# A change to a kernel

A Trainium2 kernel in raw Bass. Each change is traced through the code before it is run; then its result is given, and at the end why.

## The inputs

From the reference program:

~~~python
D_MODEL = 1024
BATCH = 1
SEQ = 512
DEPTH = 2
DEC_BATCH = 8
DEC_SEQ = 8
PAST_LEN = 4096
PAGE_SIZE = 128
N_META = 16
RET_HEADS = 4
RET_DK = 256
RET_DV = 512
RET_QK = RET_HEADS * RET_DK
RET_V = RET_HEADS * RET_DV
CHUNK = 128
ROPE_BASE = 10000.0
LRU_WIDTH = 1536
LRU_BLOCKS = 16
LRU_BLOCK = LRU_WIDTH // LRU_BLOCKS
CONV_W = 4
LRU_C = 8.0
EPS = 1e-6
SPLIT_IDX = (RET_QK,
             2 * RET_QK,
             2 * RET_QK + RET_V,
             2 * RET_QK + 2 * RET_V,
             2 * RET_QK + 2 * RET_V + LRU_WIDTH,
             2 * RET_QK + 2 * RET_V + 2 * LRU_WIDTH,
             2 * RET_QK + 2 * RET_V + 2 * LRU_WIDTH + D_MODEL)
IN_COLS = 2 * RET_QK + 2 * RET_V + 2 * LRU_WIDTH + 2 * D_MODEL
kernel_name = "hybrid_retention_rglru_meta_step"
_drawn_inputs = setup_inputs
def setup_inputs(seed: int = 0) -> dict:
    key = jax.random.key(seed)
    ks = jax.random.split(key, 24)
    f32 = jnp.float32
    a0 = jax.random.uniform(ks[12], (DEPTH, LRU_WIDTH), f32, 0.9, 0.999)
    return {
        "x_prompt": jax.random.normal(ks[0], (BATCH, SEQ, D_MODEL), f32),
        "x_sample": jax.random.normal(ks[1], (DEC_BATCH, DEC_SEQ, D_MODEL), f32),
        "state_ret": 0.3 * jax.random.normal(ks[2], (DEPTH, DEC_BATCH, RET_HEADS, RET_DK, RET_DV), f32),
        "state_conv": jax.random.normal(ks[3], (DEPTH, DEC_BATCH, CONV_W - 1, LRU_WIDTH), f32),
        "state_rglru": 0.5 * jax.random.normal(ks[4], (DEPTH, DEC_BATCH, LRU_WIDTH), f32),
        "meta_tokens": jax.random.normal(ks[5], (N_META, D_MODEL), f32),
        "ln_gain": 1.0 + 0.02 * jax.random.normal(ks[6], (DEPTH, D_MODEL), f32),
        "w_in": jax.random.normal(ks[7], (DEPTH, D_MODEL, IN_COLS), f32) * D_MODEL ** -0.5,
        "conv_w": jax.random.normal(ks[8], (DEPTH, CONV_W, LRU_WIDTH), f32) * CONV_W ** -0.5,
        "conv_b": 0.01 * jax.random.normal(ks[9], (DEPTH, LRU_WIDTH), f32),
        "w_r": jax.random.normal(ks[10], (DEPTH, LRU_BLOCKS, LRU_BLOCK, LRU_BLOCK), f32) * LRU_BLOCK ** -0.5,
        "b_r": 0.01 * jax.random.normal(ks[11], (DEPTH, LRU_WIDTH), f32),
        "w_i": jax.random.normal(ks[13], (DEPTH, LRU_BLOCKS, LRU_BLOCK, LRU_BLOCK), f32) * LRU_BLOCK ** -0.5,
        "b_i": 0.01 * jax.random.normal(ks[14], (DEPTH, LRU_WIDTH), f32),
        "lru_lambda": jnp.log(a0) - jnp.log1p(-a0),
        "gn_gain": 1.0 + 0.02 * jax.random.normal(ks[15], (DEPTH, RET_V), f32),
        "w_a": jax.random.normal(ks[16], (DEPTH, RET_V, D_MODEL), f32) * RET_V ** -0.5,
        "w_b": jax.random.normal(ks[17], (DEPTH, LRU_WIDTH, D_MODEL), f32) * LRU_WIDTH ** -0.5,
        "w_o": jax.random.normal(ks[18], (DEPTH, D_MODEL, D_MODEL), f32) * D_MODEL ** -0.5,
        "final_gain": 1.0 + 0.02 * jax.random.normal(ks[19], (D_MODEL,), f32),
    }
def setup_inputs(seed=0):
    import zlib
    import numpy as np
    out = dict(_drawn_inputs(seed))
    spreads = {}
    factors = {'b_r': 23.056, 'b_i': 8.0, 'gn_gain': 6.314, 'final_gain': 8.029}
    for name, (base, spread) in spreads.items():
        noise = np.random.default_rng([zlib.crc32(name.encode()), seed]).standard_normal(out[name].shape)
        drawn = base * np.exp(spread * noise) if base else spread * noise
        out[name] = __import__('jax').numpy.asarray(drawn.astype(out[name].dtype))
    for name, factor in factors.items():
        out[name] = (out[name] * factor).astype(out[name].dtype)
    return out
~~~

## The kernel

This version passes the check below. Parts that the changes do not touch are left out, as marked.

~~~python
import concourse.bass as bass
from concourse import mybir
from contextlib import ExitStack
import numpy as np
D_MODEL, DEPTH, SEQ, N_META = 1024, 2, 512, 16
DEC_BATCH, DEC_SEQ, PAST_LEN = 8, 8, 4096
HEADS, DK, DV = 4, 256, 512
LRU, LRU_BLOCK, CONV_W, LRU_C = 1536, 96, 4, 8.0
EPS, ROPE_BASE = 1e-6, 10000.0
P = 128
TP = N_META + SEQ
TS = DEC_BATCH * DEC_SEQ
T = TP + TS
HALF = T // 2
HALVES = ((0, HALF), (HALF, T))
KT = D_MODEL // P
LT = LRU // P
GROUPS = 4
TB = 5
TAIL = T - 4 * P
TAILP = TP - 4 * P
BLK = [P, P, P, P, TAIL]
RING = 4
AHEAD = 3
S_RING = 4
PAIRS = ((0, 0), (0, 1), (1, 0), (1, 1), (1, 2), (2, 1), (2, 2))
GATE_ROWS = (((0, 0, 96),), ((0, 96, 128), (1, 0, 64)), ((1, 64, 128), (2, 0, 32)), ((2, 0, 128),))
GATE_RECTS = ((1, 0, 96, 128, 96, 128), (1, 2, 96, 128, 0, 64), (1, 1, 0, 64, 96, 128), (1, 3, 0, 64, 0, 64),
              (2, 3, 64, 128, 64, 128), (2, 5, 64, 128, 0, 32), (2, 4, 0, 32, 64, 128), (2, 6, 0, 32, 0, 32),
              (0, 0, 0, 128, 0, 128), (3, 6, 0, 128, 0, 128))
SCORE_JOBS = (((0, 0, 256, 0),), ((1, 0, P, 0), (2, 0, P, P)), ((3, 0, P, 0), (4, 0, TAIL, P)))
INNER = (((0, 0),), ((0, P), (1, 2 * P)), ((2, 3 * P),), ((3, 4 * P),))
STAGES = ((0, 1), (2,), (3,))
LATE = 2 * P
KEY_BLOCKS = ((0, 1), (2, 3), (4,))
STACK = 4
QUAD = 32
PAIRED = 2
GROWS = 4
GREW = 2 * PAIRED + 2 * STACK
ORDER = (0, 2, 5, 7, 1, 3, 4, 6)
RAW = 4
VALUE_ORDER = (4, 0, 1, 2, 3)
LOADS = ((0, 1), (1, 2), (2, 4), (4, 6), (6, 8))
WARM = 10
def cut(l):
    first = N_META if l == DEPTH - 1 else 0
    return ((first, (first + T) // 2), ((first + T) // 2, T))
def cut_of_norm(n):
    return HALVES if n < DEPTH else cut(DEPTH - 1)
def pieces(l):
    (a, b), (_, c) = cut(l)
    return ((0, slice(a, 4 * P)), (1, slice(a, 4 * P)), (2, slice(a, 4 * P)), (3, slice(a, b)),
            (slice(0, 3), slice(4 * P, c)), (3, slice(b, c)))
PARTS = len(pieces(0))
SC_TAIL = 5 * P
SC_W = SC_TAIL + P
ROWS = 32
XPAD = TP + 3 + DEC_BATCH * (DEC_SEQ + 3)
C_COS, C_SIN = 0, T
C_D4 = 2 * T
C_KD = C_D4 + HEADS * TAIL
C_GQ = C_KD + HEADS * TB
C_G8 = C_GQ + HEADS * DEC_SEQ
C_ID = C_G8 + HEADS
C_W = C_ID + P
L_LN, L_GN = 0, KT
L_CW = L_GN + HEADS * 4
L_CB = L_CW + LT * CONV_W
L_BR = L_CB + LT
L_BI = L_BR + LT
L_LAM = L_BI + LT
L_CST = L_LAM + LT
L_H0 = L_CST + LT * DEC_BATCH * 3
L_W = L_H0 + LT * DEC_BATCH
SEQS = 1 + DEC_BATCH
def constants():
# ... lines 78 to 81 left out
    pos = np.concatenate([np.arange(TP), np.tile(PAST_LEN + np.arange(DEC_SEQ), DEC_BATCH)]).astype(np.float32)
# ... lines 83 to 87 left out
    scale = DK ** -0.5
# ... lines 89 to 106 left out
class Phase:
    def __init__(self, before, passes, units, jobs):
        ring = [name for name, _ in jobs if name[0] != "apart"]
        self.passes, self.units, self.count = passes, units, len(ring)
        self.job0, self.unit0, self.full0 = before
# ... lines 112 to 122 left out
        self.after = (self.job0 + passes * len(ring), self.unit0 + passes * units, self.full0 + passes * full)
def halves(name, ends):
    return [((name, 0), 0), ((name, 1), ends)]
def phases():
# ... lines 127 to 145 left out
    for g in range(2):
        def apart(which):
            return [(("apart", g, which, gate, n), 0) for gate in range(2) for n in range(2)]
        for t in range(5):
# ... lines 150 to 159 left out
    at = (0, 0, 0)
    for name, passes, units, jobs in (("R", HEADS, 16, r), ("L", 2, 12, l), ("GA", 2, 4, four), ("GB", 2, 4, four),
                                      ("B", 1, 12, b), ("O", 2, 4, four)):
        out[name] = Phase(at, passes, units, jobs)
        at = out[name].after
    return out, at
PH, (JOBS_LAYER, UNITS_LAYER, FULL_LAYER) = phases()
UNITS = DEPTH * UNITS_LAYER
def trunk(nc, x_in, w_units, gate_w, packs, final_gain, consts, decay, state_ret,
          y_out, ret_p, ret_s, conv_out, h_out):
    f32, f32r = mybir.dt.float32, mybir.dt.float32r
    ALU, ACT = mybir.AluOpType, mybir.ActivationFunctionType
    MUL, ADD, SUB = ALU.mult, ALU.add, ALU.subtract
    ds = bass.ds
    ctx = ExitStack()
    with ctx:
        top = [nc.sbuf_base]
        def keep(name, shape, dt=f32):
            at = (top[0] + 31) // 32 * 32
            top[0] = at + int(np.prod(shape[1:])) * 4
            return nc.alloc_sbuf_tensor_at(name, shape, dt, offset=at)
        def alias(name, of_offset, shape, dt=f32):
            return nc.alloc_sbuf_tensor_at(name, shape, dt, offset=of_offset)
        xn_hi, xn_lo = keep("xn_hi", [P, KT, T], f32r), keep("xn_lo", [P, KT, T], f32r)
        w_hi = keep("w_hi", [P, RING, 1024], f32r)
        top[0] = (top[0] + 31) // 32 * 32
        w_raw = alias("w_raw", top[0], [P, RING, 1024])
        w_lo = keep("w_lo", [P, RING, 1024], f32r)
        acc = keep("acc", [P, KT, T])
        cst = keep("cst", [P, C_W])
# ... lines 190 to 203 left out
        def place(plan, start):
            at, out = start, {}
            for name, shape, dt in plan:
                at = (at + 31) // 32 * 32
                out[name] = (at, nc.alloc_sbuf_tensor_at(name, shape, dt, offset=at))
                at += int(np.prod(shape[1:])) * 4
            assert at <= nc.sbuf_usable_end, (at, nc.sbuf_usable_end)
            return out
        R = place([("qk", [P, 4, T], f32), ("qk_hi", [P, 4, T], f32r), ("vo", [P, TB * 512], f32),
# ... lines 213 to 252 left out
        def zl_of(g, t):
            return ob[:, LT - 1, :] if (g, t) == (1, 2) else zl[:, t, :]
# ... lines 255 to 266 left out
        trig = alias("trig", R["sc"][0], [P, 2, T])
        rstd = alias("rstd", nc.sbuf_usable_end // 32 * 32 - T * 4, [P, T])
        assert R["S"][0] + S_RING * 2 * DV * 4 <= nc.sbuf_usable_end // 32 * 32 - T * 4
        assert 2 * T <= 2 * SC_W
        xnf = alias("xnf", R["zz"][0] + 2 * T * 4, [P, 2, T])
        rot_k = alias("rot_k", R["kst"][0], [P, 2, T])
        assert R["kst"][0] + 2 * T * 4 <= R["kst3"][0]
        yT = alias("yT", Lr["xpad"][0], [P, KT, T])
        cos, sin = cst[:, C_COS:C_COS + T], cst[:, C_SIN:C_SIN + T]
        ident = cst[:, C_ID:C_ID + P]
        x_scr = nc.dram_tensor("x_scr", [DEPTH - 1, P, KT * T], f32, kind="Internal").ap()
        k_scr = nc.dram_tensor("k_scr", [TAIL // 8, STACK, 8, DK], f32, kind="Internal").ap()
        v_scr = nc.dram_tensor("v_scr", [TAIL // 8, STACK, 8, DV], f32, kind="Internal").ap()
        pair = [ctx.enter_context(nc.psum_tensor(f"bank{i}", [P, 2 * 512], f32)) for i in range(RING // 2)]
        pair += [ctx.enter_context(nc.psum_tensor(n, [P, 2 * 512], f32)) for n in ("sums", "last")]
        bank = [pair[i // 2][:, i % 2 * 512:i % 2 * 512 + 512] for i in range(RING)]
        sums = [pair[2][:, 0:512], pair[2][:, 512:1024]]
        v_last, o_last = pair[3][:, 0:512], pair[3][:, 512:1024]
        grown = sums + [v_last, o_last]
        def first_grown(c, i):
            return grown[i] if i < PAIRED else psum_of("R", ("grown", c, i - PAIRED))
        kt_bank = [sums[0], sums[1], sums[0]]
        def sem(name):
            return ctx.enter_context(nc.semaphore(name))
        unit_in = [sem(f"unit_in{i}") for i in range(RING)]
        unit_hi, unit_lo, unit_done = sem("unit_hi"), sem("unit_lo"), sem("unit_done")
        psum_full = sem("psum_full")
        bank_free = [sem(f"bank_free{i}") for i in range(RING)]
        const_in, trig_in, ones_ready, x_ready, x_stored, x_again = (sem(n) for n in (
            "const_in", "trig_in", "ones_ready", "x_ready", "x_stored", "x_again"))
        gain_in = sem("gain_in")
        xgh_ready, xg_ready = sem("xgh_ready"), sem("xg_ready")
        x_init = [sem(f"x_init{i}") for i in range(len(LOADS))]
        first_in, first_hi_ready, first_lo_ready, eps_ready = (sem(n) for n in (
            "first_in", "first_hi_ready", "first_lo_ready", "eps_ready"))
        sq_ready, sqs_ready, sum_ready, std_ready, xnf_ready, xnh_ready, xn_ready = (sem(n) for n in (
            "sq_ready", "sqs_ready", "sum_ready", "std_ready", "xnf_ready", "xnh_ready", "xn_ready"))
        lam_ready, lamexp_ready, par_ready = sem("lam_ready"), sem("lamexp_ready"), sem("par_ready")
        oapl_ready = sem("oapl_ready")
        qz_clear = sem("qz_clear")
        lp_in, dec_in, qk_ready = sem("lp_in"), sem("dec_in"), sem("qk_ready")
        qkh_ready, qkl_ready, kt_full, kt_free, kt_ready, kth_ready = (sem(n) for n in (
            "qkh_ready", "qkl_ready", "kt_full", "kt_free", "kt_ready", "kth_ready"))
        vth_ready, scm_ready, sch_ready, zero_ready, rest_ready, scr_in, st_in = (sem(n) for n in (
            "vth_ready", "scm_ready", "sch_ready", "zero_ready", "rest_ready", "scr_in", "st_in"))
        vscr_in = sem("vscr_in")
        v_tail_full, v_tail_ready = sem("v_tail_full"), sem("v_tail_ready")
        zt_ready, ktok_ready, vtok_ready, sc_ready = (sem(n) for n in (
            "zt_ready", "ktok_ready", "vtok_ready", "sc_ready"))
        oraw_ready, o_last_full, var_ready, rsd_ready, on_ready = (sem(n) for n in (
            "oraw_ready", "o_last_full", "var_ready", "rsd_ready", "on_ready"))
        s_in = [sem(f"s_in{i}") for i in range(S_RING)]
        s_out = [sem(f"s_out{i}") for i in range(S_RING)]
        s_upd, sp_ready, sp_out = sem("s_upd"), sem("sp_ready"), sem("sp_out")
        spx_hi, spx_lo, tail_full, state_full = sem("spx_hi"), sem("spx_lo"), sem("tail_full"), sem("state_full")
        grown_full, grown_free = sem("grown_full"), sem("grown_free")
        oa_ready, oah_ready, oal_ready, r_done, ret_stored = (sem(n) for n in (
            "oa_ready", "oah_ready", "oal_ready", "r_done", "ret_stored"))
        gwh_ready, gwl_ready, xch_ready, xcl_ready = (sem(n) for n in (
            "gwh_ready", "gwl_ready", "xch_ready", "xcl_ready"))
        gw_free, gw_in = sem("gw_free"), [sem("gw_in0"), sem("gw_in1")]
# ... lines 328 to 335 left out
        def wait_job(eng, ph, l, it, name):
            p = PH[ph]
            if p.ends[name]:
                eng.wait_ge(unit_done, l * UNITS_LAYER + it * p.units + (p.unit0 + p.nth[name]))
            else:
                eng.wait_ge(psum_full, l * FULL_LAYER + it * p.full + (p.full0 + p.nth[name]))
        def apart(eng):
            eng.sem_inc(passed, 1)
        def psum_of(ph, name):
            return bank[PH[ph].index[name] % RING]
        def freed(ph, name):
            return bank_free[PH[ph].index[name] % RING]
        def wait_bank(eng, ph, l, it, name):
            p = PH[ph]
            n = p.index[name]
            eng.wait_ge(bank_free[n % RING], l * (JOBS_LAYER // RING) + it * (p.count // RING)
                        + ((p.job0 + n) // RING + 1))
        GROUP = [4] + [KT] * DEPTH
        NORM_AT = {1: (0, 1), 2: (2, 3), 3: (4, 5), 4: (6,), 5: (7,)}
        def buffer(n, k):
            return k % 2
        def added(n, k):
            each = [sum(1 for j in range(KT) if j % g) for g in GROUP]
            return sum(each[:n]) + sum(1 for j in range(k + 1) if j % GROUP[n])
        def is_value(u):
            at = u % UNITS_LAYER
            return at < HEADS * 16 and 4 <= at % 16 < 8
        def arrived(u):
            return 16 * sum(2 if is_value(n) else 1 for n in range(u % RING, u + 1, RING))
        def v_bank(j):
            return psum_of("R", ("v", j)) if j < 4 else v_last
        def split_hi(act, ph, l, it, i):
            p = PH[ph]
            n = i + AHEAD
            if l * UNITS_LAYER + it * p.units + p.unit0 + n >= UNITS:
                return
            act.wait_ge(unit_in[n % RING], arrived(l * UNITS_LAYER + it * p.units + p.unit0 + n))
            act.activation(w_hi[:, n % RING, :], w_raw[:, n % RING, :], ACT.Copy).then_inc(unit_hi, 1)
        def split_lo(dve, ph, l, it, i):
            p = PH[ph]
            n = i + AHEAD
            if l * UNITS_LAYER + it * p.units + p.unit0 + n >= UNITS:
                return
            dve.wait_ge(unit_hi, l * UNITS_LAYER + it * p.units + (p.unit0 + n + 1))
            dve.tensor_tensor(w_lo[:, n % RING, :], w_raw[:, n % RING, :], w_hi[:, n % RING, :].bitcast(f32),
                              SUB).then_inc(unit_lo, 1)
        block = ctx.enter_context(nc.Block())
        @block.sync
        def _(sp):
            def load_x(n):
                a, b = LOADS[n]
                sp.dma_start(acc[:, a:b, :].rearrange("p k t -> p (k t)"), x_in[:, a * T:b * T])\
                    .then_inc(x_init[n], 16)
            def load_unit(i):
                sp.dma_start(w_raw[:, i, :], w_units[i]).then_inc(unit_in[i], 16)
            load_x(0)
            sp.dma_start(w_raw[:, 0, 0:4 * P], w_units[0][:, 0:4 * P]).then_inc(first_in, 16)
            load_x(1)
            load_x(2)
            sp.dma_start(w_raw[:, 0, 4 * P:8 * P], w_units[0][:, 4 * P:8 * P]).then_inc(unit_in[0], 16)
            load_x(3)
            load_unit(1)
            load_x(4)
            sp.dma_start(cst[:, 0:C_D4], consts[:, 0:C_D4]).then_inc(trig_in, 16)
            load_unit(2)
            sp.dma_start(cst[:, C_D4:C_W], consts[:, C_D4:C_W]).then_inc(const_in, 16)
            load_unit(3)
            sp.dma_start(fgain[:, :], final_gain).then_inc(const_in, 16)
            sp.wait_ge(zero_ready, 1)
            sp.dma_start(k_scr[:, 3], kst3[0:TAIL, :].bitcast(f32)).then_inc(scr_in, 16)
            for n in range(2):
                sp.dma_start(v_scr[:, 3, :, n * DK:n * DK + DK], kst3[0:TAIL, :].bitcast(f32)).then_inc(vscr_in, 16)
            def key_rows(hh):
                sp.wait_ge(ktok_ready, hh + 1)
                if hh:
                    sp.wait_ge(st_in, hh * 64)
                for n, src in enumerate((ktok_hi, ktok_lo, ktok_hi)):
                    sp.dma_start(k_scr[:, n], src[0:TAIL, 4, :].bitcast(f32)).then_inc(scr_in, 16)
            def key_stack(hh):
                if hh % HEADS == 0:
                    sp.wait_ge(zero_ready, hh // HEADS + 1)
                sp.wait_ge(scr_in, 16 + hh * 48 + 48)
                sp.dma_start(kst[:, :, :].bitcast(f32), stacked(k_scr)).then_inc(st_in, 16)
                sp.dma_start(kst3[0:STACK * TAILP, :].bitcast(f32), k_scr[0:2].rearrange("s p r e -> (s p r) e"))\
                    .then_inc(st_in, 16)
            def value_rows(hh):
                sp.wait_ge(vth_ready, hh * TB + 1)
                for n in range(2):
                    sp.dma_start(v_scr[:, n], vtok_hi[0:TAIL, 4, :].bitcast(f32)).then_inc(vscr_in, 16)
                sp.wait_ge(v_tail_ready, hh + 1)
                sp.dma_start(v_scr[:, 2], vtok_lo[0:TAIL, 4, :].bitcast(f32)).then_inc(vscr_in, 16)
            def value_stack(hh):
                sp.wait_ge(vscr_in, 32 + hh * 48 + 48)
                sp.dma_start(vst[:, :, :].bitcast(f32), stacked(v_scr)).then_inc(st_in, 16)
                sp.dma_start(vst3[0:STACK * TAILP, :].bitcast(f32), v_scr[0:2].rearrange("s p r e -> (s p r) e"))\
                    .then_inc(st_in, 16)
            def stacked(scr):
                return scr[2:10].rearrange("(g q) p r e -> (q p r) g e", g=2)
            for u in range(RING, UNITS):
                l, at = u // UNITS_LAYER, u % UNITS_LAYER
                sp.wait_ge(unit_done, u + 1 - RING)
                if is_value(u):
                    n = at % 16 - 4
                    for i in range(2):
                        k = 2 * n + i
                        sp.dma_start(w_raw[:, u % RING, i * DV:i * DV + DV].rearrange("p (c w) -> p c w", c=4),
                                     w_units[u - n:u - n + 4, :, k * P:k * P + P].rearrange("c p w -> p c w"))\
                            .then_inc(unit_in[u % RING], 16)
                else:
                    sp.dma_start(w_raw[:, u % RING, :], w_units[u]).then_inc(unit_in[u % RING], 16)
                if at < HEADS * 16:
                    hh = l * HEADS + at // 16
# ... lines 448 to 460 left out
        def _(pool):
            pool.memset(eps[:, :], EPS)
            pool.memset(minus_half[:, 0:TB], -0.5)
            pool.drain().then_inc(eps_ready, 1)
            pool.wait_ge(x_init[len(LOADS) - 1], 16)
            pool.dma_start(lp[:, KT:L_W], packs[0][:, KT:L_W]).then_inc(lp_in, 16)
            pool.dma_start(dec[:, :], decay[0]).then_inc(dec_in, 16)
            def power(tiles, rows, n):
                pool.wait_ge(var_ready, n)
                pool.tensor_tensor(rstd_gn[0:rows, tiles], mv[0:rows, tiles, 1], minus_half[0:rows, tiles],
                                   ALU.pow).then_inc(rsd_ready, 1)
            for l in range(0, DEPTH):
# ... lines 473 to 479 left out
                for h in range(0, HEADS):
                    hh = l * HEADS + h
                    def uses(slot):
                        return len(range(slot, DEC_BATCH, S_RING))
                    def load_state(n):
                        s, b = n % S_RING, ORDER[n]
                        src = state_ret[ds(l, 1), b, ds(h, 1), :].rearrange("l h (c p) e -> p (l h c) e", c=2)
                        pool.dma_start(S[:, s, :, :], src).then_inc(s_in[s], 16)
                    def store_state(n):
                        s, b = n % S_RING, ORDER[n]
                        dst = ret_s[ds(l, 1), b, ds(h, 1), :].rearrange("l h (c p) e -> p (l h c) e", c=2)
                        pool.dma_start(dst, S[:, s, :, :]).then_inc(s_out[s], 16)
                    for n in range(S_RING):
                        load_state(n)
                    if h == 0:
                        for k in range(KT):
                            pool.wait_ge(xnh_ready, l * KT + k + 1)
                            apart(pool)
                            pool.tensor_tensor(xn_lo[:, k, :], xnf[:, k % 2, :], xn_hi[:, k, :].bitcast(f32), SUB)\
                                .then_inc(xn_ready, 1)
# ... lines 500 to 503 left out
                    for pair in range(S_RING // PAIRED):
                        pool.wait_ge(s_upd, hh * (DEC_BATCH // PAIRED) + (pair + 1))
                        apart(pool)
                        for n in range(pair * PAIRED, pair * PAIRED + PAIRED):
                            store_state(n)
                        for n in range(pair * PAIRED, pair * PAIRED + PAIRED):
                            pool.wait_ge(s_out[n], (hh * uses(n) + 1) * 16)
                            apart(pool)
                            load_state(n + S_RING)
                    power(slice(0, 4), P, hh * 2 + 1)
                    power(slice(4, 5), P, hh * 2 + 2)
                    pool.wait_ge(on_ready, hh * 2 + 2)
                    for k in range(3):
                        what = (slice(None),) + pieces(l)[k]
                        pool.wait_ge(oah_ready, hh * PARTS + (k + 1))
                        apart(pool)
                        pool.tensor_tensor(oa_lo[what], oa[what], oa_hi[what].bitcast(f32), SUB).then_inc(oapl_ready, 1)
                    pool.dma_start(dec[:, :], decay[ds(h + 1, 1)].rearrange("o p w -> (o p) w")).then_inc(dec_in, 16)
                    pool.wait_ge(sp_ready, hh + 1)
                    apart(pool)
                    dst = ret_p[ds(l, 1), ds(h, 1), :].rearrange("l h (c p) e -> p (l h c) e", c=2)
                    pool.dma_start(dst, Sp[:, :, :]).then_inc(sp_out, 16)
                    for pair in range(S_RING // PAIRED, DEC_BATCH // PAIRED):
                        pool.wait_ge(s_upd, hh * (DEC_BATCH // PAIRED) + (pair + 1))
                        apart(pool)
                        for n in range(pair * PAIRED, pair * PAIRED + PAIRED):
                            store_state(n)
                    for s in range(S_RING):
                        pool.wait_ge(s_out[s], (hh * uses(s) + uses(s)) * 16)
                    pool.wait_ge(sp_out, hh * 16 + 16)
                    pool.sem_inc(ret_stored, 1)
                def load_gates(g):
                    pool.wait_ge(gw_free, l * 6 + (g + 1))
                    apart(pool)
                    src = gate_w[l * GROUPS + g].rearrange("p (a q c) -> p a q c", a=2, q=len(PAIRS))
                    dst = gw[:, g % 2, :, :].rearrange("p a (q c) -> p a q c", q=4)
                    for to, q, r0, r1, c0, c1 in GATE_RECTS:
                        pool.dma_start(dst[r0:r1, :, to, c0:c1], src[r0:r1, :, q, c0:c1]).then_inc(gw_in[g % 2], 16)
                def mix(g, to, tile, r0, r1, which):
                    left, right = (mix_hi, xc_hi) if which == 0 else (mix_lo, xc_lo)
                    pool.dma_start(left[r0:r1, to, :].bitcast(f32), right[r0:r1, tile, :].bitcast(f32))\
                        .then_inc(mix_in[to], 16)
                def mixes(g):
                    gg = l * GROUPS + g
                    pool.wait_ge(gw_free, l * 6 + g + 2)
                    for tiles_done, parts in ((2, ((0, 0, 96, 128), (0, 1, 0, 96), (1, 1, 64, 128))), (3, ((1, 2, 0, 64),))):
                        for which, ready in enumerate((xch_ready, xcl_ready)):
                            pool.wait_ge(ready, gg * 3 + tiles_done)
                            apart(pool)
                            for to, tile, r0, r1 in parts:
                                mix(g, to, tile, r0, r1, which)
                pool.wait_ge(gw_free, l * 6 + 1)
                pool.memset(gw[:, :, :, P:3 * P], 0.0)
                pool.drain()
                load_gates(0)
                load_gates(1)
                mixes(0)
                load_gates(2)
                mixes(1)
                load_gates(3)
                mixes(2)
                mixes(3)
                pool.wait_ge(ob_ready, l * LT + LT)
                apart(pool)
                pool.dma_start(xT[:, :, :].rearrange("p k t -> p (k t)"), x_in if l == 0 else x_scr[l - 1])\
                    .then_inc(x_again, 16)
                pool.dma_start(lp[:, :], packs[ds(l + 1, 1)].rearrange("o p w -> (o p) w")).then_inc(lp_in, 16)
                pool.dma_start(conv_out[ds(l, 1)].rearrange("o p w -> (o p) w"),
                               conv_new[:, :, :, :].rearrange("p a b c -> p (a b c)")).then_inc(lru_out, 16)
                pool.dma_start(h_out[ds(l, 1)].rearrange("o p w -> (o p) w"),
                               h_new[:, :, :].rearrange("p a b -> p (a b)")).then_inc(lru_out, 16)
                pool.wait_ge(lru_out, l * 32 + 32)
                pool.sem_inc(lru_left, 1)
                if l + 1 < DEPTH:
                    pool.wait_ge(x_ready, l * KT + KT)
                    pool.dma_start(x_scr[l], acc[:, :, :].rearrange("p k t -> p (k t)")).then_inc(x_stored, 16)
            pool.wait_ge(lru_out, 32 * DEPTH)
            pool.wait_ge(lp_in, 16 * (DEPTH + 1))
            pool.wait_ge(dec_in, 16 * (DEPTH * HEADS + 1))
            pool.wait_ge(x_stored, 16 * (DEPTH - 1))
        @block.scalar
        def _(act):
            def root(n, which=(0, 1)):
                if 0 in which:
                    act.activation(tiny[:, 1, :], ones[:, 0:LT], ACT.Sqrt)
                for i in which:
                    a, b = cut_of_norm(n)[i]
                    act.wait_ge(sum_ready, 2 * n + i + 1)
                    act.activation(rstd[:, a:b], sums[i][:, 0:b - a], ACT.Sqrt, scale=1.0 / D_MODEL,
                                   bias=eps[:, 0:1]).then_inc(std_ready, 1)
            def square(n, k, of, cols=slice(0, T)):
                if k % GROUP[n]:
                    before = [j for j in range(k) if j % GROUP[n] and buffer(n, j) == buffer(n, k)]
                    if before:
                        act.wait_ge(sqs_ready, added(n, before[-1]))
                    act.activation(sq[:, buffer(n, k), cols], of, ACT.Square).then_inc(sq_ready, 1)
                else:
                    act.activation(sqs[:, k // GROUP[n], cols], of, ACT.Square).then_inc(sq_ready, 1)
            def final_gained(k, a, b):
                act.activation(yT[:, k, a:b], acc[:, k, a:b], ACT.Copy, scale=fgain[:, k:k + 1]).then_inc(yg_ready, 1)
            def gain_hi(l, k):
                act.activation(xg_hi[:, k, :], acc[:, k, :], ACT.Copy, scale=lp[:, L_LN + k:L_LN + k + 1])\
                   .then_inc(xgh_ready, 1)
            def first_hi(i):
                act.wait_ge(unit_in[i], 16)
                act.activation(w_hi[:, i, :], w_raw[:, i, :], ACT.Copy).then_inc(unit_hi, 1)
            act.dma_start(lp[:, 0:KT], packs[0][:, 0:KT]).then_inc(gain_in, 16)
            act.wait_ge(ones_ready, 1)
            act.activation(tiny[:, 1, :], ones[:, 0:LT], ACT.Square)
            act.wait_ge(gain_in, 16)
            act.wait_ge(x_init[0], 16)
            gain_hi(0, 0)
            act.wait_ge(first_in, 16)
            act.activation(w_hi[:, 0, 0:4 * P], w_raw[:, 0, 0:4 * P], ACT.Copy).then_inc(first_hi_ready, 1)
            act.wait_ge(x_init[1], 16)
            gain_hi(0, 1)
            for n in range(2, len(LOADS)):
                act.wait_ge(x_init[n], 16)
                for k in range(*LOADS[n]):
                    gain_hi(0, k)
                if n == 2:
                    act.wait_ge(unit_in[0], 16)
                    act.activation(w_hi[:, 0, 4 * P:8 * P], w_raw[:, 0, 4 * P:8 * P], ACT.Copy).then_inc(unit_hi, 1)
                elif n == 3:
                    first_hi(1)
# ... lines 629 to 632 left out
            for l in range(0, DEPTH):
                first = cut(l)[0][0]
                root(l)
                def norm_hi(k):
                    act.wait_ge(xnf_ready, l * KT + (k + 1))
                    act.activation(xn_hi[:, k, :], xnf[:, k % 2, :], ACT.Copy).then_inc(xnh_ready, 1)
                for h in range(0, HEADS):
                    hh = l * HEADS + h
                    def tanh_z(i, which=(0, 1)):
                        for n in which:
                            a, b = cut(l)[n]
                            name = (("proj", i), n)
                            wait_job(act, "R", l, h, name)
                            act.activation(zz[:, i - 8, a:b], psum_of("R", name)[:, 0:b - a], ACT.Tanh, scale=0.5)\
                               .then_inc(zt_ready, 1)
                    def high_state(stage):
                        for c in range(2):
                            act.wait_ge(state_full, hh * 6 + stage * 2 + c + 1)
                            act.activation(so_far[stage][0][:, c, :], sums[c][:, :], ACT.Copy).then_inc(spx_hi, 1)
# ... lines 652 to 715 left out
                act.wait_ge(lam_ready, l + 1)
                act.activation(tiny[:, 1, :], tiny[:, 0, :], ACT.Exp, scale=-1.0).then_inc(lamexp_ready, 1)
                def xb(it, g, t):
                    gg = l * GROUPS + it * 2 + g
# ... lines 720 to 743 left out
                def high_xc(gg, t):
                    act.wait_ge(xc_ready, gg * 3 + (t + 2))
                    apart(act)
                    act.activation(xc_hi[:, t, :], xc[:, t, :], ACT.Copy).then_inc(xch_ready, 1)
# ... lines 748 to 779 left out
                def tanh_g(ph, it, i):
                    for n, (a, b) in enumerate(cut(l)):
                        name = (("proj", i), n)
                        if ph == "GB":
                            act.wait_ge(ga_used, l * 16 + it * 8 + (i * 2 + n + 1))
                        wait_job(act, ph, l, it, name)
                        apart(act)
                        act.activation(sg[:, ds(it * 4 + i, 1), a:b].rearrange("p o t -> p (o t)"),
                                       psum_of(ph, name)[:, 0:b - a], ACT.Tanh, scale=0.5)\
                           .then_inc(freed(ph, name), 1)
                        act.drain().then_inc(ga_ready if ph == "GA" else gb_ready, 1)
                xb(0, 0, 0)
                split_hi(act, "L", l, 0, 0)
                for it in range(0, 2):
                    for g in range(2):
                        gg = l * GROUPS + it * 2 + g
                        xb(it, g, 1)
                        split_hi(act, "L", l, it, g * 6 + 1)
                        act.wait_ge(gw_in[g], (l * 2 + it + 1) * 16 * len(GATE_RECTS))
                        act.activation(gw_hi[:, :, :], gw[:, g, :, :], ACT.Copy).then_inc(gwh_ready, 1)
                        high_xc(gg, 0)
# ... lines 801 to 885 left out
        def _(dve):
            def rstd_root(n, i):
                a, b = cut_of_norm(n)[i]
                dve.wait_ge(std_ready, 2 * n + i + 1)
                dve.reciprocal(rstd[:, a:b], rstd[:, a:b])
# ... lines 891 to 898 left out
            def add_square(n, k, cols=slice(0, T), count=None):
                if k % GROUP[n]:
                    part = sqs[:, k // GROUP[n], cols]
                    dve.wait_ge(sq_ready, n * KT + k + 1 if count is None else count)
                    dve.tensor_tensor(part, part, sq[:, buffer(n, k), cols], ADD).then_inc(sqs_ready, 1)
            def gain_lo(l, k):
                dve.wait_ge(xgh_ready, l * KT + k + 1)
                dve.scalar_tensor_tensor(xg_lo[:, k, :], acc[:, k, :], lp[:, L_LN + k:L_LN + k + 1],
                                         xg_hi[:, k, :].bitcast(f32), MUL, SUB).then_inc(xg_ready, 1)
            def first_lo(i):
                dve.wait_ge(unit_hi, i + 1)
                dve.tensor_tensor(w_lo[:, i, :], w_raw[:, i, :], w_hi[:, i, :].bitcast(f32), SUB).then_inc(unit_lo, 1)
            dve.wait_ge(gain_in, 16)
            for n, (a, b) in enumerate(LOADS):
                dve.wait_ge(x_init[n], 16)
# ... lines 914 to 919 left out
                elif n == 2:
                    dve.wait_ge(unit_hi, 1)
                    dve.tensor_tensor(w_lo[:, 0, 4 * P:8 * P], w_raw[:, 0, 4 * P:8 * P],
                                      w_hi[:, 0, 4 * P:8 * P].bitcast(f32), SUB).then_inc(unit_lo, 1)
                elif n == 3:
                    first_lo(1)
# ... lines 926 to 929 left out
            for l in range(0, DEPTH):
# ... lines 931 to 934 left out
                def trig_half(i):
                    a, b = HALVES[i]
                    rstd_root(l, i)
                    dve.drain()
                    dve.wait_ge(trig_in, 16)
                    dve.tensor_tensor(trig[:, 0, a:b], cos[:, a:b], rstd[:, a:b], MUL)
                    dve.tensor_tensor(trig[:, 1, a:b], sin[:, a:b], rstd[:, a:b], MUL)
                    dve.drain()
# ... lines 943 to 951 left out
                def norm(k):
                    if k >= 2:
                        dve.wait_ge(xn_ready, l * KT + k - 1)
                    dve.scalar_tensor_tensor(xnf[:, k % 2, :], acc[:, k, :], lp[:, L_LN + k:L_LN + k + 1],
                                             rstd[:, :], MUL, MUL).then_inc(xnf_ready, 1)
                for h in range(0, HEADS):
# ... lines 958 to 973 left out
                    def grow_four(c):
                        dve.wait_ge(grown_full, hh * GROWS + (PAIRED + c + 1))
                        for s in range(S_RING):
                            dve.wait_ge(s_in[s], (hh * (DEC_BATCH // S_RING) + 2) * 16)
                            dve.scalar_tensor_tensor(S[:, s, c, :], S[:, s, c, :], cst[:, ds(h + C_G8, 1)],
                                                     grown[s][:, :], MUL, ADD).then_inc(grown_free, 1)
                            if c == 1 and s % PAIRED:
                                dve.drain().then_inc(s_upd, 1)
                    def silu(i, which=(0, 1)):
                        for n in which:
                            a, b = cut(l)[n]
                            name = (("proj", i), n)
                            dve.wait_ge(zt_ready, hh * 8 + ((i - 8) * 2 + n + 1))
                            wait_job(dve, "R", l, h, name)
                            dve.scalar_tensor_tensor(zz[:, i - 8, a:b], zz[:, i - 8, a:b], 1.0,
                                                     psum_of("R", name)[:, 0:b - a], ADD, MUL)\
                               .then_inc(freed("R", name), 1)
                    def low_state(stage):
                        for c in range(2):
                            dve.wait_ge(spx_hi, hh * 6 + stage * 2 + c + 1)
                            hi, lo = so_far[stage]
                            dve.tensor_tensor(lo[:, c, :], sums[c][:, :], hi[:, c, :].bitcast(f32), SUB)\
                               .then_inc(spx_lo, 1)
# ... lines 997 to 1128 left out
                    def variance(j, last):
                        rows = P
                        dve.wait_ge(oraw_ready, hh * TB + (j + 1))
                        dve.bn_stats(stats[0:rows, j, :], o_tok[0:rows, j, :])
                        dve.drain()
                        dve.bn_aggr(mv[0:rows, j, :], stats[0:rows, j, :])
                        dve.drain()
                        last_op = dve.tensor_scalar(mv[0:rows, j, 1:2], mv[0:rows, j, 1:2], EPS, None, ADD)
                        if last:
                            last_op.then_inc(var_ready, 1)
                    def normalize(j):
                        rows = P
                        return dve.tensor_scalar(o_tok[0:rows, j, :], o_tok[0:rows, j, :], mv[0:rows, j, 0:1],
                                                 rstd_gn[0:rows, j:j + 1], SUB, MUL)
                    def low_oa(k):
                        what = (slice(None),) + pieces(l)[k]
                        dve.wait_ge(oah_ready, hh * PARTS + (k + 1))
                        dve.tensor_tensor(oa_lo[what], oa[what], oa_hi[what].bitcast(f32), SUB).then_inc(oal_ready, 1)
                    def gate(c, a, b, ps):
                        return dve.scalar_tensor_tensor(oa[:, c, a:b], ps, gn_half[:, ds(h * 4 + c, 1)], zz[:, c, a:b],
                                                        MUL, MUL)
# ... lines 1150 to 1177 left out
                    def samples(tile):
                        return tile.rearrange("p (j r) -> p j r", j=4)
                    def transposed(c):
                        return last[:, c * P:c * P + P].rearrange("p (j r) -> p j r", j=4)[:, :, 16:32]
# ... lines 1182 to 1199 left out
                    for two in range(KT // 2):
                        for n, (a, b) in enumerate(cut(l)):
                            for m in (2 * two, 2 * two + 1):
# ... lines 1203 to 1207 left out
                                else:
                                    dve.tensor_tensor(acc[:, m, a:b], psum_of("R", name)[:, 0:b - a], acc[:, m, a:b],
                                                      ADD).then_inc(freed("R", name), 1)
                            if n == 0 and two % 2 == 0:
                                grow_four(two // 2)
# ... lines 1213 to 1243 left out
                def conv(it, g, t):
                    gg, tile = l * GROUPS + it * 2 + g, g * 3 + t
                    def w(j):
                        return lp[:, ds(it * (6 * CONV_W) + (L_CW + tile * CONV_W + j), 1)]
# ... lines 1248 to 1260 left out
                    dve.scalar_tensor_tensor(xc[:, t, TP:T].rearrange("p (b x) -> p b x", b=DEC_BATCH),
                                             xs[:, :, 3:11], w(3), cs[:, :, 0:8], MUL, ADD).then_inc(xc_ready, 1)
                def silu(it, g, t):
                    gg = l * GROUPS + it * 2 + g
                    for n, (a, b) in enumerate(cut(l)):
                        name = (("proj", g, 3 + t), n)
                        dve.wait_ge(zlt_ready, gg * 6 + (t * 2 + n + 1))
                        wait_job(dve, "L", l, it, name)
                        dve.scalar_tensor_tensor(zl_of(g, t)[:, a:b], zl_of(g, t)[:, a:b], 1.0,
                                                 psum_of("L", name)[:, 0:b - a], ADD, MUL)\
                           .then_inc(freed("L", name), 1)
                def low_xc(gg, t):
                    dve.wait_ge(xch_ready, gg * 3 + (t + 1))
                    dve.tensor_tensor(xc_lo[:, t, :], xc[:, t, :], xc_hi[:, t, :].bitcast(f32), SUB)\
                       .then_inc(xcl_ready, 1)
                def inputs(it, g):
                    gg = l * GROUPS + it * 2 + g
                    for t in range(3):
                        if t < 2:
                            dve.wait_ge(i_ready, gg * 2 + (t + 1))
                        dve.tensor_tensor(ii[:, t, :], ii[:, t, :], xc[:, t, :], MUL)
                        if t == 0:
                            split_lo(dve, "L", l, it, g * 6 + 6)
                    for t in range(3):
                        dve.drain()
                        dve.wait_ge(at_ready, gg * 3 + (t + 1))
                        dve.scalar_tensor_tensor(ii[:, t, :], aa[:, t, :], 1.0, ii[:, t, :], ADD, MUL)
# ... lines 1288 to 1341 left out
                for it in range(0, 2):
                    for i in range(4):
                        if (it, i) not in ((0, 0), (0, 1)):
                            split_lo(dve, "GA", l, it, i)
                        for n, (a, b) in enumerate(cut(l)):
                            dve.wait_ge(ga_ready, l * 16 + it * 8 + (i * 2 + n + 1))
                            at = acc[:, ds(it * 4 + i, 1), a:b].rearrange("p o t -> p (o t)")
                            dve.scalar_tensor_tensor(at, sg[:, ds(it * 4 + i, 1), a:b].rearrange("p o t -> p (o t)"),
                                                     1.0, at, ADD, MUL).then_inc(ga_used, 1)
                dve.drain()
                for k in range(LT):
# ... lines 1353 to 1360 left out
                def low_merged(m):
                    dve.wait_ge(mgh_ready, l * KT + (m + 1))
                    dve.tensor_tensor(xn_lo[:, m, first:], acc[:, m, first:], xn_hi[:, m, first:].bitcast(f32), SUB)\
                       .then_inc(mgl_ready, 1)
                for m in range(KT):
# ... lines 1366 to 1374 left out
                    dve.drain()
                    dve.tensor_tensor(acc[:, m, first:], acc[:, m, first:], sg[:, m, first:], ADD).then_inc(mg_ready, 1)
                    if m >= 1:
                        low_merged(m - 1)
# ... lines 1379 to 1384 left out
                def new_x(it, i, n):
                    a, b = cut(l)[n]
                    k, name = it * 4 + i, (("proj", i), n)
                    wait_job(dve, "O", l, it, name)
                    return dve.scalar_tensor_tensor(acc[:, k, a:b], psum_of("O", name)[:, 0:b - a], 0.5,
                                                    xT[:, k, a:b], MUL, ADD)
# ... lines 1391 to 1409 left out
            def result(n, k):
                a, b = cut(DEPTH - 1)[n]
                dve.wait_ge(yg_ready, 4 * (n + 2) if k >= 4 else 4)
                dve.tensor_tensor(yT[:, k:k + 2, a:b], yT[:, k:k + 2, a:b],
                                  rstd[:, a:b].rearrange("p (o t) -> p o t", o=1).to_broadcast([P, 2, b - a]), MUL)\
                   .then_inc(y_ready, 1)
            def last_tile(n, k):
                new_x(1, k - 4, n).then_inc(freed("O", (("proj", k - 4), n)), 1)
                dve.drain().then_inc(x_ready, 1)
            def last_square(n, k):
                a, b = cut(DEPTH - 1)[n]
                add_square(DEPTH, k, slice(a, b), DEPTH * KT + 4 + n * 4 + (k - 3))
# ... lines 1422 to 1439 left out
        def _(pe):
            def three(ps, slot, at, x_hi, x_lo, first, last):
                cols = slice(at * P, at * P + P)
                pe.matmul(ps, w_hi[:, slot, cols], x_hi, start=first, stop=False)
                pe.matmul(ps, w_lo[:, slot, cols], x_hi, start=False, stop=False)
                return pe.matmul(ps, w_hi[:, slot, cols], x_lo, start=False, stop=last)
            def done(ph, name, ins):
                ends = PH[ph].ends[name]
                ins.then_inc(unit_done if ends else psum_full, ends or 1)
            def wait_unit(ph, l, it, i):
                p = PH[ph]
                pe.wait_ge(unit_lo, l * UNITS_LAYER + it * p.units + (p.unit0 + i + 1))
            def project(ph, l, it, tile, i, which=(0, 1), left=None):
                x_hi, x_lo = left or (xn_hi, xn_lo)
                every = ph == "R" and 2 <= tile[1] < 4 or ph == "L" and tile[2] < 3
                wait_unit(ph, l, it, i)
                for n in which:
                    a, b = (HALVES if every else cut(l))[n]
                    name = (tile, n)
                    wait_bank(pe, ph, l, it, name)
                    ps = psum_of(ph, name)[:, 0:b - a]
                    for k in range(KT):
                        ins = three(ps, i % RING, k, x_hi[:, k, a:b], x_lo[:, k, a:b], k == 0, k == KT - 1)
                    done(ph, name, ins)
# ... lines 1464 to 1501 left out
            def three_of(ps, left_hi, left_lo, right_hi, right_lo, first, last):
                pe.matmul(ps, left_hi, right_hi, start=first, stop=False)
                pe.matmul(ps, left_lo, right_hi, start=False, stop=False)
                return pe.matmul(ps, left_hi, right_lo, start=False, stop=last)
# ... lines 1506 to 1511 left out
                    def cross(part):
                        for c in range(2):
                            for n in range(part * S_RING, part * S_RING + S_RING):
                                s, b = n % S_RING, ORDER[n]
                                at = b // 2 * QUAD
                                if c == 0:
                                    pe.wait_ge(s_in[s], (hh * (DEC_BATCH // S_RING) + (n // S_RING + 1)) * 16)
                                ins = pe.matmul(o_last[at:at + QUAD, :], qz[:, c, b * QUAD:b * QUAD + QUAD],
                                                S[:, s, c, :], start=(n < 4 and c == 0), stop=(n >= 4 and c == 1))
                        return ins
                    def grow(c):
                        pe.wait_ge(grown_free, hh * GREW + (c * PAIRED + 1))
                        for i in range(S_RING):
                            if i >= PAIRED:
                                wait_bank(pe, "R", l, h, ("grown", c, i - PAIRED))
                            ins = growth(first_grown(c, i), ORDER[i], c)
                            if i >= PAIRED:
                                done("R", ("grown", c, i - PAIRED), ins)
                            elif i == PAIRED - 1:
                                ins.then_inc(grown_full, 1)
                    def growth(to, b, c):
                        rows = slice(b % 4 * ROWS, b % 4 * ROWS + 3 * DEC_SEQ)
                        return pe.matmul(to[:, :], kst[rows, b // 4, c * P:c * P + P], vst[rows, b // 4, :],
                                         start=True, stop=True)
                    def grow_four(c):
                        pe.wait_ge(grown_free, hh * GREW + (2 * PAIRED + c * S_RING + 1))
                        if c == 0:
                            pe.wait_ge(sp_ready, hh + 1)
                        for i in range(S_RING):
                            ins = growth(grown[i], ORDER[S_RING + i], c)
                        ins.then_inc(grown_full, 1)
                    def keys(n):
                        for j in KEY_BLOCKS[n]:
                            for c in range(2):
                                at = j % 2 * DK + c * P
                                ins = pe.transpose(kt_bank[n][0:BLK[j], at:at + P],
                                                   qk[:, 2 + c, j * P:j * P + BLK[j]], ident)
                        ins.then_inc(kt_full, 1)
# ... lines 1550 to 1766 left out
def blocks(w):
    k, m = w.shape
    return w.reshape(k // P, P, m // P, P).transpose(0, 2, 1, 3)
def unit(parts):
    return np.concatenate(parts, axis=1)
# ... lines 1772 to 1779 left out
        def column(b, m):
            return unit([b[k, m] for k in range(KT)])
# ... lines 1782 to 1793 left out
def gate_blocks(w_r, w_i):
    out = np.zeros((DEPTH, GROUPS, P, 2, len(PAIRS), P), w_r.dtype)
    for gate, w in enumerate((w_r, w_i)):
        for l in range(DEPTH):
            for g in range(GROUPS):
                full = np.zeros((3 * P, 3 * P), w.dtype)
                for n in range(4):
                    full[n * LRU_BLOCK:(n + 1) * LRU_BLOCK, n * LRU_BLOCK:(n + 1) * LRU_BLOCK] = w[l, 4 * g + n]
                for q, (o, k) in enumerate(PAIRS):
                    out[l, g, :, gate, q, :] = full[k * P:(k + 1) * P, o * P:(o + 1) * P]
    return out.reshape(DEPTH * GROUPS, P, 2 * len(PAIRS) * P)
def tiles(v):
    return np.swapaxes(v.reshape(v.shape[:-1] + (-1, P)), -1, -2)
def kernel(**inputs):
# ... lines 1808 to 1816 left out
    for at, name in ((L_CB, "conv_b"), (L_BR, "b_r"), (L_BI, "b_i"), (L_LAM, "lru_lambda")):
# ... lines 1818 to 1836 left out
    for name, v in ins.items():
        v = np.ascontiguousarray(v)
        arrays[f"in_{name}"] = v
        args.append(nc.dram_tensor(f"in_{name}", v.shape, mybir.dt.from_np(v.dtype), kind="ExternalInput").ap())
    for name, shape in outs.items():
        args.append(nc.dram_tensor(f"out_{name}", shape, mybir.dt.float32, kind="ExternalOutput").ap())
# ... lines 1843 to 1852 left out
~~~

## The check

Each version is built for the chip and then run in the instruction-level simulator with its race detector on. The run must end, and the outputs must be finite and agree with the reference within bounds. A version can fail by a data race, a semaphore race, a deadlock, NaN or inf, wrong values, a read of memory that it has not written, or a refusal by the build. The simulator fills memory that was never written with NaN and refuses most reads of bytes that still belong to an earlier tile.

## Change 1, to the kernel above

~~~diff
--- before.py
+++ after.py
@@ -294,7 +294,7 @@
         bank_free = [sem(f"bank_free{i}") for i in range(RING)]
         const_in, trig_in, ones_ready, x_ready, x_stored, x_again = (sem(n) for n in (
             "const_in", "trig_in", "ones_ready", "x_ready", "x_stored", "x_again"))
-        gain_in = sem("gain_in")
+        gain_in, minus_hi, lo_in = sem("gain_in"), sem("minus_hi"), [sem(f"lo_in{i}") for i in range(RING)]
         xgh_ready, xg_ready = sem("xgh_ready"), sem("xg_ready")
         x_init = [sem(f"x_init{i}") for i in range(len(LOADS))]
         first_in, first_hi_ready, first_lo_ready, eps_ready = (sem(n) for n in (
@@ -364,6 +364,9 @@
             return 16 * sum(2 if is_value(n) else 1 for n in range(u % RING, u + 1, RING))
         def v_bank(j):
             return psum_of("R", ("v", j)) if j < 4 else v_last
+        GATED = range(PH["GA"].unit0, PH["GB"].after[1])
+        def gated(l, at):
+            return l * len(GATED) + at - GATED.start
         def split_hi(act, ph, l, it, i):
             p = PH[ph]
             n = i + AHEAD
@@ -371,10 +374,18 @@
                 return
             act.wait_ge(unit_in[n % RING], arrived(l * UNITS_LAYER + it * p.units + p.unit0 + n))
             act.activation(w_hi[:, n % RING, :], w_raw[:, n % RING, :], ACT.Copy).then_inc(unit_hi, 1)
+            if it * p.units + p.unit0 + n in GATED:
+                act.drain()
+                act.activation(w_lo[:, n % RING, :], w_hi[:, n % RING, :].bitcast(f32), ACT.Copy, scale=-1.0)\
+                   .then_inc(minus_hi, 1)
         def split_lo(dve, ph, l, it, i):
             p = PH[ph]
             n = i + AHEAD
             if l * UNITS_LAYER + it * p.units + p.unit0 + n >= UNITS:
+                return
+            if it * p.units + p.unit0 + n in GATED:
+                dve.wait_ge(lo_in[n % RING], 16 * (gated(l, it * p.units + p.unit0 + n) // RING + 1))
+                dve.sem_inc(unit_lo, 1)
                 return
             dve.wait_ge(unit_hi, l * UNITS_LAYER + it * p.units + (p.unit0 + n + 1))
             dve.tensor_tensor(w_lo[:, n % RING, :], w_raw[:, n % RING, :], w_hi[:, n % RING, :].bitcast(f32),
@@ -563,6 +574,13 @@
                 load_gates(3)
                 mixes(2)
                 mixes(3)
+                def add_raw(at):
+                    pool.wait_ge(minus_hi, gated(l, at) + 1)
+                    apart(pool)
+                    pool.dma_start(w_lo[:, at % RING, :], w_units[l * UNITS_LAYER + at], accum_op=ADD)\
+                        .then_inc(lo_in[at % RING], 16)
+                for at in GATED[0:5]:
+                    add_raw(at)
                 pool.wait_ge(ob_ready, l * LT + LT)
                 apart(pool)
                 pool.dma_start(xT[:, :, :].rearrange("p k t -> p (k t)"), x_in if l == 0 else x_scr[l - 1])\
@@ -574,6 +592,8 @@
                                h_new[:, :, :].rearrange("p a b -> p (a b)")).then_inc(lru_out, 16)
                 pool.wait_ge(lru_out, l * 32 + 32)
                 pool.sem_inc(lru_left, 1)
+                for at in GATED[5:]:
+                    add_raw(at)
                 if l + 1 < DEPTH:
                     pool.wait_ge(x_ready, l * KT + KT)
                     pool.dma_start(x_scr[l], acc[:, :, :].rearrange("p k t -> p (k t)")).then_inc(x_stored, 16)
~~~

### Trace

1. The hunks in order.
- Semaphores: adds `minus_hi` and four `lo_in[i]`.
- Helpers: adds `GATED` and `gated(l, at)`.
- `split_hi`: for gated units, a scalar-engine drain, then `w_lo = -w_hi` with `minus_hi` +1.
- `split_lo`: for gated units, the subtraction becomes a wait on `lo_in` and a bare `sem_inc(unit_lo, 1)`.
- Pool, first part: `add_raw` for five units, between `mixes(3)` and the `ob_ready` wait.
- Pool, second part: `add_raw` for the other gated units after `lru_left`.

2. The range. Units per phase follow from the printed tuples: R 4*16 = 64, L 2*12 = 24, GA 8, GB 8, B 12, O 8. `GA.unit0` is 88 and `GB.after[1]` is 96 + 2*4 = 104. `GATED` is therefore 88..103, 16 units, and `UNITS_LAYER` is 124. Both 88 and 124 are multiples of RING = 4, so `at % RING`, `n % RING` and `gated % RING` name one slot.

3. Which calls meet a gated unit? L with it=1, i=9 gives 64+12+12 = 88. `inputs(1,1)` calls i=12, giving 91. GA (0,0) would also give 91 and GA (0,1) would give 92; the printed loop skips exactly those two. GA (0,2) gives 93. GB (1,0) gives 96+4+3 = 103, and GB (1,1) gives 104, which is not gated. The last O call gives 116+4+6 = 126, outside the range, so next-layer units do not match it. Helper calls in left-out lines cannot be enumerated, but the unit numbering has one split per unit.

4. Bytes. `w_raw = alias("w_raw", top[0], ...)` is followed by `w_lo = keep("w_lo", ...)` at the same aligned address. Does writing `-w_hi` destroy raw data still needed? Yes, it overwrites raw, but after the first activation has read it, with `act.drain()` between. The raw value is then fetched again from `w_units[l * UNITS_LAYER + at]` in DRAM. The result is -hi + raw, the old low part. Is that the same layout as the load? For a non-value unit, SP loads `w_units[u]` straight into the slot. `is_value` needs at < 64, so all gated units qualify.

5. `lo_in` counts. Unit 88, l=0: gated 0, slot 0, wait 16. Unit 92: gated 4, slot 0, wait 32. Unit 103: gated 15, slot 3, wait 64. Layer 1, unit 88: gated 16, wait 80, after four earlier DMAs on slot 0. Could two DMAs share a slot semaphore in flight? Unit 92's DMA needs `minus_hi` 5, hence its `unit_in`, hence `sp.wait_ge(unit_done, u + 1 - RING)` for unit 88, hence PE after `lo_in[0]` reached 16. One is in flight per slot, so a full 16 means landed, as the Trainium skill's DMA page requires.

6. Orders around the accumulate. The old contents `-w_hi` precede it through `minus_hi`, which is attached to the activation. Its read-modify-write has no competing access: the SP load preceded through `unit_in`, and the next load follows `unit_done`. PE reads `w_lo` after `unit_lo`, raised only after `dve.wait_ge(lo_in...)`. PE also reads `w_hi`, ordered through the same chain: scalar, Pool, DMA, Vector, PE. The dropped `unit_hi` wait is covered because `minus_hi` comes later on the same engine than the `w_hi` write.

7. Is the bare `sem_inc(unit_lo, 1)` able to overtake an earlier `tensor_tensor(...).then_inc(unit_lo, 1)`? The skill's PSUM page says sequencer instructions do not wait for completion. The only critical neighbour is unit 87 (L it=1, i=8) before unit 88. Unit 88's `lo_in` comes from Pool after `mixes(3)`, which waits `xcl_ready` for all three tiles of the group. If the subtraction for 87 precedes the last `low_xc` in the in-order Vector queue, it has completed by then. The placement is left out, but i=8 goes with the third x tile, before that tile's low part could exist. Later gated increments are all sequencer ones in order; unit 104's completion increment comes after them.

8. Does the Vector wait for unit 88 close a cycle with `mixes(3)`? Pool reaches `add_raw(88)` after `xcl_ready` gg*3+3 and after `gw_free` l*6+5. If `split_lo(..., 9)` stood before `low_xc(3, 2)` on the Vector queue, both would hang. The deciding Vector lines, about 1288 to 1341, are left out. Printed hints: `high_xc(gg, 0)` follows right after the second x tile; units g*6+3.. are the z tiles, worked after the x tiles. That leaves room for the low parts before i=9, but does not prove it. `gw_free` 5 needs only the previous groups' gates. This stays open, without a printed failure.

9. Does Pool's `ob_ready` wait cut off units 93 on? Units 88..92 are issued before it, and 93 is the first split inside the GA loop. All Vector work for the recurrence sits before that loop, if `ob_ready` is raised there. The loop `for k in range(LT)` after GA has its body left out; it could hold low parts instead. The cut at five matches exactly the two skipped GA calls. `add_raw(92)` needs `minus_hi` 5, which rests on what the old Vector split of 92 already needed through `unit_hi`.

10. The remaining Pool waits: `lru_out` rests on output DMAs already issued. The next layer's state loads come after unit 103's add, which needs scalar, Vector, SP and PE progress. No printed wait there returns to Pool's later work.

11. Legality. Accumulate and cast are both software-DGE features by the skill's DMA page, and this DMA is issued from Pool. Destination `w_lo` is float32r and source float32, so it casts. Would the source be rounded before the add, leaving zero low parts? The Trainium skill does not say where the rounding falls; rounding on the write gives the old value. Row length 1024 elements is below the 2048 maximum of the accumulate unit. No index repeats. The scalar Copy with `scale=-1.0` on SBUF is ordinary, and -hi is exact. Five semaphores are added; the printed list stays below the 256 on the core, of which some are reserved.

12. Forecast. Slot arithmetic, counts and data orders close. The riskiest new access is the accumulate into `w_lo`, closed by `pool.wait_ge(minus_hi, gated(l, at) + 1)` before it and the Vector wait on `lo_in` after it. Residual risks are a hang over the hidden order of `low_xc` and i=9, and the accumulate-with-cast. The split at five units fits the hidden order, so a pass is expected.

Verdict before the run: it passes the check (chance of passing: 64 in 100).

### Result

The version passed the check. It also gave the right result on a Trainium2 chip.

## Why change 1 passed

A near version failed with a semaphore race:

~~~text
SemaphoreRace: DVE (I-6110) waits for semaphore $120 lo_in >= 16, which can be met by Pool (I-1211) (incremented it to 16) and also by Pool (I-1214) (incremented it to 32): on hardware the wait may pass after either.
~~~

From that version to this one:

~~~diff
--- before.py
+++ after.py
@@ -295,5 +295,5 @@
         const_in, trig_in, ones_ready, x_ready, x_stored, x_again = (sem(n) for n in (
             "const_in", "trig_in", "ones_ready", "x_ready", "x_stored", "x_again"))
-        gain_in, minus_hi, lo_in = sem("gain_in"), sem("minus_hi"), sem("lo_in")
+        gain_in, minus_hi, lo_in = sem("gain_in"), sem("minus_hi"), [sem(f"lo_in{i}") for i in range(RING)]
         xgh_ready, xg_ready = sem("xgh_ready"), sem("xg_ready")
         x_init = [sem(f"x_init{i}") for i in range(len(LOADS))]
@@ -385,5 +385,5 @@
                 return
             if it * p.units + p.unit0 + n in GATED:
-                dve.wait_ge(lo_in, 16 * (gated(l, it * p.units + p.unit0 + n) + 1))
+                dve.wait_ge(lo_in[n % RING], 16 * (gated(l, it * p.units + p.unit0 + n) // RING + 1))
                 dve.sem_inc(unit_lo, 1)
                 return
@@ -579,6 +579,6 @@
                     apart(pool)
                     pool.dma_start(w_lo[:, at % RING, :], w_units[l * UNITS_LAYER + at], accum_op=ADD)\
-                        .then_inc(lo_in, 16)
-                for at in GATED[0:4]:
+                        .then_inc(lo_in[at % RING], 16)
+                for at in GATED[0:5]:
                     add_raw(at)
                 pool.wait_ge(ob_ready, l * LT + LT)
@@ -593,5 +593,5 @@
                 pool.wait_ge(lru_out, l * 32 + 32)
                 pool.sem_inc(lru_left, 1)
-                for at in GATED[4:]:
+                for at in GATED[5:]:
                     add_raw(at)
                 if l + 1 < DEPTH:
~~~

It could most easily have broken at the Vector wait that stands for "this unit's low part is in `w_lo`". Pool's `add_raw` issues each accumulating DMA after `minus_hi` only, so the adds for units 88 and 89, in different slots, can be in flight together.

The near version counted all of them on one `lo_in`. The message shows the wait `lo_in >= 16` met by Pool I-1211, which raised it to 16, or by I-1214, which raised it to 32. These are likely the first two adds. The rule comes from the message, and the Trainium skill's DMA page gives the chip's reason: increments from a later DMA's engines can fill the count before the first has landed.

Here `.then_inc(lo_in[at % RING], 16)` and `// RING + 1` give each slot its own count. Within a slot, unit 92's add needs `minus_hi` 5. That needs `unit_in` for 92, whose load waits `unit_done` 89, and unit 88's matmuls followed `lo_in[0] >= 16`. So one add per slot is in flight.

The data order also holds: `-w_hi` is written after the scalar drain, then `minus_hi`, the add, `lo_in`, `unit_lo` and the matmul. The chip run was right too.

The trace in hindsight. The forecast was right. Step 5 decided it: slot 0 waits 16, 32, then 80 for layer 1's unit 88, with one add in flight per slot. Step 7's placement of unit 87's subtraction, step 8's order of `low_xc` against the split with i=9, its reading of `gw_free` 5, and step 9's place of `ob_ready` rested on left-out lines. The passing run settles the doubts of steps 8 and 9: no hang occurs. The values on the simulator and on the chip settle step 11's doubt about accumulating into a float32r destination for these inputs. Whether the split at five, rather than four, was needed is not run separately.

To carry over. When a change hands per-slot work to DMAs that can be in flight together, check that each slot has its own completion semaphore, and that the slot's next DMA is ordered after the wait on the previous one or after the previous one's full increment.
